# A change to a kernel

A Trainium2 kernel in raw Bass. Each change is traced through the code before it is run; then its result is given, and at the end why.

## The inputs

From the reference program:

~~~python
D_MODEL = 1024
BATCH = 1
SEQ = 2048
DEPTH = 2
RET_HEADS = 4
RET_QK_DIM = 64
RET_V_DIM = 128
RET_CHUNK = 128
MLA_HEADS = 4
MLA_Q_RANK = 384
MLA_KV_RANK = 256
MLA_NOPE_DIM = 128
MLA_ROPE_DIM = 64
MLA_V_DIM = 128
ATTN_BLOCK = 128
ROPE_DIM = 64
ROPE_BASE = 10000.0
CONV_WIDTH = D_MODEL
CONV_KERNEL = 31
EPS = 1e-6
RET_WIDTH = RET_HEADS * RET_V_DIM
MLA_WIDTH = MLA_HEADS * MLA_V_DIM
MIX_WIDTH = RET_WIDTH + MLA_WIDTH
EV_SPLITS = (RET_HEADS * RET_QK_DIM, RET_HEADS * RET_QK_DIM, RET_WIDTH, RET_WIDTH,
             MLA_Q_RANK, MLA_KV_RANK, MLA_ROPE_DIM, MLA_WIDTH)
EV_IN_WIDTH = 2 * RET_HEADS * RET_QK_DIM + 2 * RET_WIDTH + MLA_Q_RANK + MLA_KV_RANK + MLA_ROPE_DIM + MLA_WIDTH
OD_IN_WIDTH = 3 * CONV_WIDTH
N_EVEN = (DEPTH + 1) // 2
N_ODD = DEPTH // 2
kernel_name = 'hybrid_retention_mla_conformer_encoder'
~~~

The reference program's inputs, by name, type and shape:

~~~text
x: float32 [1, 2048, 1024]
c: float32 [1, 1024]
positions: int32 [1, 2048]
ada_w: float32 [2, 1024, 3072]
ada_b: float32 [2, 3072]
pre_g: float32 [2, 1024]
post_g: float32 [2, 1024]
ev_w_in: float32 [1, 1024, 2752]
ev_dec_f: float32 [1, 4]
ev_dec_b: float32 [1, 4]
ev_q_norm_g: float32 [1, 384]
ev_w_uq: float32 [1, 384, 768]
ev_kv_norm_g: float32 [1, 256]
ev_w_ukv: float32 [1, 256, 1024]
ev_w_out: float32 [1, 1024, 1024]
od_w_in: float32 [1, 1024, 3072]
od_b_in: float32 [1, 3072]
od_dw_w: float32 [1, 31, 1024]
od_dw_b: float32 [1, 1024]
od_ln_g: float32 [1, 1024]
od_ln_b: float32 [1, 1024]
od_w_out: float32 [1, 1024, 1024]
~~~

## The kernel

This version passes the check below. Parts that the changes do not touch are left out, as marked.

~~~python
import math
from contextlib import ExitStack
import concourse.bass as bass
from concourse import mybir
F32 = mybir.dt.float32
F32R = mybir.dt.float32r
I32 = mybir.dt.int32
ALU = mybir.AluOpType
ACT = mybir.ActivationFunctionType
AX = mybir.AxisListType
P = 128
D = 1024
S = 2048
NT = S // P
# ... lines 15 to 19 left out
NOPE, ROPE = 128, 64
HALF = ROPE // 2
TAPS = 31
PAD = TAPS // 2
RET_COLS = 2 * H * DK + 2 * H * DV
MLA_COLS = QR + KVR + ROPE + H * DV
SCALE = float(NOPE + ROPE) ** -0.5
BANK = 512
# ... lines 28 to 37 left out
RP_END = 2560
class Store:
    pass
LINE = 512
RESIDUE = 128
def lined_up(at):
    return at + (RESIDUE - at) % LINE
# ... lines 45 to 60 left out
def counters(nc, ctx):
# ... lines 62 to 65 left out
    def sem(name):
        taken.append(nc.alloc_semaphore(name=name))
        return taken[-1]
    ctx.callback(end)
    return sem
def open_store(nc, ctx, early):
    st = Store()
    def sb(name, shape, dt=F32):
        return ctx.enter_context(nc.sbuf_tensor(name, shape, dt))
    def sb_early(name, shape, dt=F32):
        return early.enter_context(nc.sbuf_tensor(name, shape, dt))
    st.const = sb("const", [P, C_FWD])
    st.cols = sb("cols", [P, K_END])
    st.silu_c = sb("silu_c", [P, KD])
    st.gain = sb("gain", [P, 2, KD])
    st.shift = sb("shift", [P, 2, KD])
    st.gate = [sb("gate0", [P, D])]
    st.q_w = sb("q_w", [P, H, 2])
    st.k_w = sb("k_w", [P, H, 2])
    st.c_w = sb("c_w", [P, 2, H])
# ... lines 86 to 91 stand in the diff
    st.decay = sb_early("decay", [P, H, P])
    def dram(name, shape, dt=F32):
        name = 'scratch_' + name
        return nc.dram_tensor(name, shape, dt, kind="Internal").ap()
    st.h_t = dram("h_t", [NT, P, D])
    st.ret_pack = dram("ret_pack", [NT, P, RP_END])
    st.mix = dram("mix", [S, D])
    st.q_t = dram("q_t", [H, P, S])
    st.k_t = dram("k_t", [H, P, S])
    st.qr_t = dram("qr_t", [H, ROPE, S])
    st.v = dram("v", [S, H * DV])
    st.mla_gate = dram("mla_gate", [S, H * DV])
    st.x1 = dram("x1", [S, D])
    st.conv = dram("conv", [KD, P, S])
    st.odd_gate = dram("odd_gate", [KD, P, S])
    return st
def setup(nc, st, const, cols, row, positions, turning, ada_w, layer, w, w_hi, w_raw, w_in, xt, x_pieces, xn, ps_h, spare):
    with ExitStack() as ctx:
        def sb(name, shape, dt=F32):
            return ctx.enter_context(nc.sbuf_tensor(name, shape, dt))
        sem = counters(nc, ctx)
# ... lines 113 to 127 left out
        acc = spare[:, 0:2 * D]
# ... lines 129 to 158 left out
        def _(sp):
# ... lines 160 to 164 left out
            for i, src in enumerate(x_pieces):
                sp.dma_start(xt[:, i, :], src).then_inc(x_ahead[i], 16)
# ... lines 167 to 170 left out
            for j in range(3):
                for k in range(KD // 2):
                    sp.dma_start(w_raw[:, 2 * k:2 * k + 2, j * BANK:(j + 1) * BANK],
                                 w_view[k][:, :, j * BANK:(j + 1) * BANK]).then_inc(w_in[j], 16)
# ... lines 175 to 314 left out
def project_retention(nc, st, x, xt, xn, ps_h, w_hi, w_lo, w_raw, w_in, h_hi, h_lo, pack, ahead, ada_w):
    with ExitStack() as ctx:
        def sb(name, shape, dt=F32):
            return ctx.enter_context(nc.sbuf_tensor(name, shape, dt))
        sem = counters(nc, ctx)
# ... lines 320 to 330 left out
        def bank(name):
            return ctx.enter_context(nc.psum_tensor(name, [P, BANK], F32))
# ... lines 333 to 338 left out
        x_in = [sem(f"x_in{i}") for i in range(2)]
# ... lines 340 to 405 left out
        def _(act):
# ... lines 407 to 413 left out
            def turn_out(t, s, pair):
# ... lines 415 to 417 left out
                for k in range(KD):
                    src = (ps_h0, ps_h1)[k // 4]
# ... lines 420 to 504 left out
        def _(dve):
# ... lines 506 to 528 left out
            def split_w(j):
                for k in range(2, 4):
# ... lines 531 to 533 left out
                    dve.tensor_tensor(w_lo[:, *at], w_raw[:, *at], w_hi[:, *at].bitcast(F32),
                                      ALU.subtract).then_inc(wlo_done[j], 1)
# ... lines 536 to 567 left out
        def _(pe):
# ... lines 569 to 575 left out
            def project(dst, s, c, done):
                for k in range(KD):
                    hi, lo = h_hi[s][:, k, :], h_lo[s][:, k, :]
# ... lines 579 to 582 left out
            def tile(t, s, more):
# ... lines 584 to 611 left out
                for h in range(H):
                    mm = pe.matmul(ps_kv[:, h * DV:(h + 1) * DV], kwv[:, h, :],
                                   pack[s][:, RP_V + h * DV:RP_V + (h + 1) * DV], start=True, stop=True)
# ... lines 615 to 617 left out
            tile(1, 1, True)
            with pe.Fori(1, NT // 2 - 1) as j:
                for s in range(2):
# ... lines 621 to 627 stand in the diff
        sem = counters(nc, ctx)
        def sb_twice(name, shape):
            at = (nc.sbuf_base + 31) // 32 * 32
            return sb(name, shape, F32R), nc.alloc_sbuf_tensor_at(name + "_raw", shape, F32, offset=at)
        CKV, MG = QR, QR + KVR + ROPE
# ... lines 633 to 655 left out
        rot = sb("rot", [P, H + 1, 2, HALF])
        v_sb = sb("v_sb", [P, H * DV])
        mg = sb("mg", [P, H * DV])
        def bank(name):
            return ctx.enter_context(nc.psum_tensor(name, [P, BANK], F32))
# ... lines 661 to 677 left out
        mg_done = sem("mg_done")
# ... lines 679 to 706 left out
        rot_done = sem("rot_done")
        tq_done = sem("tq_done")
        tk_done = sem("tk_done")
# ... lines 710 to 717 stand in the diff
        ukv_view = w_ukv.rearrange("(k p) n -> p k n", p=P)
        row_tiles = {n: a.rearrange("(n p) d -> n p d", p=P) for n, a in
                     (("mix", st.mix), ("v", st.v), ("mg", st.mla_gate))}
# ... lines 721 to 732 left out
        def _(sp):
# ... lines 734 to 736 left out
            def load_pack(t, s):
                hold(sp, st, mix_ready, t - 1)
                hold(sp, st, fwd_done, t - 1)
                sp.dma_start(pack[s][:], st.ret_pack[t]).then_inc(pack_in[s], 16)
            def store_turned(t, s):
                hold(sp, st, tq_out, t + 1)
                hold(sp, st, tk_out, 2 * t + 2)
                for view, b, n in ((k_view, 4, 4), (q_view, 0, 4), (qr_view, 8, 2)):
                    src = turned[s][:, b * P:(b + n) * P]
                    sp.dma_start(view[t], src.rearrange("p (b t) -> p b t", b=n)).then_inc(turned_stored[s], 16)
            def first_group():
                sp.wait_ge(mix_ready, NT - 1)
                sp.wait_ge(fwd_done, NT - 1)
                for s in range(2):
                    sp.wait_ge(turned_stored[s], 48 * 6)
                (q, qr, *ks) = early
                sp.dma_start(q[:], st.q_t[0][:, 0:BANK]).then_inc(q_in, 16)
                for half in range(2):
                    sp.dma_start(qr[half * ROPE:(half + 1) * ROPE, :], st.qr_t[0][:, 0:BANK]).then_inc(q_in, 16)
                for i, k in enumerate(ks):
                    sp.dma_start(k[:], st.k_t[0][:, i * BANK:(i + 1) * BANK]).then_inc(k_in[i], 16)
            def tile(t, s, pair):
# ... lines 759 to 768 stand in the diff
                    sp.dma_start(dst[:, 0:H * DV], src[:]).then_inc(rows_stored, 16)
            for k in range(KD // 2):
                sp.dma_start(wi_raw[:, 2 * k:2 * k + 2, LORA:], tail_view[k][:, :, RET_COLS + LORA:RET_COLS + MLA_COLS])\
                  .then_inc(tail_in[k], 16)
            sp.dma_start(ukv_raw[:], ukv_view).then_inc(ukv_in, 16)
# ... lines 774 to 782 stand in the diff
                act.wait_ge(ht_in, 16 * (t - 1))
                act.wait_ge(mg_done, t)
                act.activation(h_hi[s][:], ht[:], ACT.Copy).then_inc(hi_ready, 1)
            def turns_out(t, s, pair):
                act.wait_ge(tk_done, t + 1)
                act.wait_ge(turned_stored[s], 48 * pair)
                act.activation(turned[s][:, 4 * P:8 * P], ps_tk[:], ACT.Copy).then_inc(tk_out, 1)
                act.wait_ge(tr_done, t + 1)
                act.activation(turned[s][:, 8 * P:10 * P], ps_tr[:, 0:2 * P], ACT.Copy)
                act.activation(kr_keep[s * ROPE:(s + 1) * ROPE, bass.ds(pair * P, P)], ps_tr[0:ROPE, 2 * P:3 * P], ACT.Copy)\
                   .then_inc(tk_out, 1)
            def tile(t, s, pair):
# ... lines 795 to 804 left out
                act.activation(cn[:, QR:], ps_ckv[:, 0:KVR], ACT.Copy, scale=rstd[:, 1:2]).then_inc(cn_ready, 1)
# ... lines 806 to 809 left out
                act.wait_ge(mg_done, t + 1)
                act.wait_ge(rows_stored, 48 * t)
                act.activation(mg[:], ps_mg[:], ACT.Silu).then_inc(mg_out, 1)
                act.wait_ge(c_turned, t + 1)
                act.wait_ge(qr_done, t)
                act.activation(ct_hi[:, 0:4 * P], ps_cq[:], ACT.Copy)
# ... lines 816 to 826 stand in the diff
                    act.activation(ukv_hi[:, k, :], ukv_raw[:, k, :], ACT.Copy,
                                   scale=st.cols[:, K_KVG + k:K_KVG + k + 1]).then_inc(up_hi, 1)
                act.wait_ge(uq_in, 16)
                for k in range(QR // P):
                    act.activation(uq_hi[:, k, :], uq_raw[:, k, :], ACT.Copy,
                                   scale=st.cols[:, K_QG + k:K_QG + k + 1]).then_inc(up_hi, 1)
            act.sem_inc(hi_ready, 2)
            for k in range(KD):
                act.activation(wi_hi[:, k, 0:LORA], first_raw[:, k, :], ACT.Copy).then_inc(lora_hi, 1)
            for k in range(KD // 2):
                act.wait_ge(tail_in[k], 16)
                at = slice(2 * k, 2 * k + 2), slice(LORA, MLA_COLS)
                act.activation(wi_hi[:, *at], wi_raw[:, *at], ACT.Copy).then_inc(tail_hi, 1)
# ... lines 840 to 842 left out
        def _(pool):
            def tile(t, s, pair):
# ... lines 845 to 847 left out
                hold(pool, st, ms_ready, t + 1)
                pool.tensor_tensor(rstd[:], ms[:], st.neg_half[:, 0:2], ALU.pow).then_inc(rstd_ready, 1)
                hold(pool, st, mv_done, t + 1)
# ... lines 851 to 862 stand in the diff
                pool.tensor_tensor(wi_lo[:, *at], wi_raw[:, *at], wi_hi[:, *at].bitcast(F32), ALU.subtract).then_inc(mg_lo, 1)
            over_tiles(pool, tile)
        @block.vector
        def _(dve):
            def split_h(t, s):
                hold(dve, st, hi_ready, t + 1)
                dve.tensor_tensor(h_lo[s][:], ht[:], h_hi[s][:].bitcast(F32), ALU.subtract).then_inc(lo_ready, 1)
            def tile(t, s, pair):
# ... lines 871 to 877 left out
                dve.tensor_copy(both[DK:P, :], pack[s][DK:P, RP_ST:RP_END]).then_inc(both_ready, 1)
# ... lines 879 to 896 left out
                dve.tensor_tensor(ct_lo[:, 4 * P:5 * P], ps_ckv[:, 0:P], ct_hi[:, 4 * P:5 * P].bitcast(F32),
                                  ALU.subtract).then_inc(clo_ready, 1)
                hold(dve, st, o_done, t + 1)
                for h in range(H):
                    ins = dve.bn_stats(stats[:, h, :], ps_o[:, h * DV:(h + 1) * DV])
                ins.then_inc(stats_done, 1)
                hold(dve, st, stats_done, t + 1)
# ... lines 904 to 909 stand in the diff
                hold(dve, st, rows_stored, 48 * t)
                for h in range(H):
                    ins = dve.tensor_scalar(mixr[:, h * DV:(h + 1) * DV], ps_o[:, h * DV:(h + 1) * DV],
                                            mv[:, h, 0:1], rv[:, 1, h:h + 1], ALU.subtract, ALU.mult)
                ins.then_inc(ro_ready, 1)
                hold(dve, st, cn_ready, t + 1)
# ... lines 916 to 921 stand in the diff
                hold(dve, st, qr_done, t + 1)
                z = ps_s[:, 0:H * ROPE].rearrange("p (h f) -> p h f", f=HALF)
                rch = rc[:, 0:H].rearrange("p h a f -> p (h a) f")
# ... lines 925 to 933 left out
            def split_up():
                for k in range(KVR // P):
                    dve.wait_ge(up_hi, k + 1)
                    dve.scalar_tensor_tensor(ukv_lo[:, k, :], ukv_raw[:, k, :], st.cols[:, K_KVG + k:K_KVG + k + 1],
                                             ukv_hi[:, k, :].bitcast(F32), ALU.mult, ALU.subtract).then_inc(up_lo, 1)
                for k in range(QR // P):
                    dve.wait_ge(up_hi, KVR // P + k + 1)
                    dve.scalar_tensor_tensor(uq_lo[:, k, :], uq_raw[:, k, :], st.cols[:, K_QG + k:K_QG + k + 1],
                                             uq_hi[:, k, :].bitcast(F32), ALU.mult, ALU.subtract).then_inc(up_lo, 1)
            dve.sem_inc(lo_ready, 2)
            for k in range(KD):
                dve.wait_ge(lora_hi, k + 1)
                dve.tensor_tensor(wi_lo[:, k, 0:LORA], first_raw[:, k, :], wi_hi[:, k, 0:LORA].bitcast(F32),
                                  ALU.subtract).then_inc(lora_lo, 1)
            for k in range(KD // 2):
                at = slice(2 * k, 2 * k + 2), slice(LORA, MG)
                dve.wait_ge(tail_hi, k + 1)
                dve.tensor_tensor(wi_lo[:, *at], wi_raw[:, *at], wi_hi[:, *at].bitcast(F32), ALU.subtract).then_inc(kr_lo, 1)
            for k in range(KD // 4, KD // 2):
                at = slice(2 * k, 2 * k + 2), slice(MG, MLA_COLS)
# ... lines 954 to 959 stand in the diff
                for k in range(nk):
                    pe.matmul(dst, a_lo(k), b_hi(k), start=k == 0, stop=False)
                    pe.matmul(dst, a_hi(k), b_lo(k), start=False, stop=False)
                    mm = pe.matmul(dst, a_hi(k), b_hi(k), start=False, stop=k == nk - 1)
                mm.then_inc(done, 1)
            def in_columns(dst, s, c, n, done):
                project(dst[:, 0:n], lambda k: h_hi[s][:, k, :], lambda k: h_lo[s][:, k, :],
                        lambda k: wi_hi[:, k, c:c + n], lambda k: wi_lo[:, k, c:c + n], KD, done)
            def first_columns(s):
                for k in range(KD):
                    pe.wait_ge(lora_lo, k + 1)
                    hi, lo = h_hi[s][:, k, :], h_lo[s][:, k, :]
# ... lines 972 to 979 left out
            def turn_heads(t):
# ... lines 981 to 986 left out
                pe.wait_ge(tk_out, 2 * t)
# ... lines 988 to 994 left out
                pe.transpose(ps_tr[0:ROPE, 2 * P:3 * P], rv2[:, 2 * P:2 * P + ROPE], ident).then_inc(tr_done, 1)
            def tile(t, s, pair):
# ... lines 997 to 1022 left out
                for b in range(5):
                    src = cn[:, b * P:(b + 1) * P]
# ... lines 1025 to 1039 left out
                def up(dst, w_hi, w_lo, width, lo, n, nk, c0, done):
                    project(dst[:, 0:H * n].rearrange("p (h c) -> p h c", h=H),
                            lambda k: ct_hi[:, (c0 + k) * P:(c0 + k + 1) * P], lambda k: ct_lo[:, (c0 + k) * P:(c0 + k + 1) * P],
                            lambda k: part(w_hi, k, width, lo, n), lambda k: part(w_lo, k, width, lo, n), nk, done)
                up(ps_cq, ukv_hi, ukv_lo, NOPE + DV, 0, NOPE, KVR // P, QR // P, kn_done)
                up(ps_ckv, ukv_hi, ukv_lo, NOPE + DV, NOPE, DV, KVR // P, QR // P, v_done)
                pe.wait_ge(mg_out, t + 1)
                up(ps_mg, uq_hi, uq_lo, NOPE + ROPE, 0, NOPE, QR // P, 0, qn_done)
# ... lines 1048 to 1054 stand in the diff
        sem = counters(nc, ctx)
        QB = 4
# ... lines 1057 to 1064 stand in the diff
        q_st, qr_st, *k_st = early
        k_st.append(sb("k_st3", [P, BANK]))
        v_hi, v_lo = [sb(f"v_{x}", [P, NK, DV], F32R) for x in ("hi", "lo")]
# ... lines 1068 to 1077 stand in the diff
        v_st = [sb(f"v_st{i}", [P, QB, DV]) for i in range(QB)]
        o_t = sb("o_t", [P, GQ])
        gate = sb("gate_in", [P, QB, DV])
        ada = sb("ada2", [P, 3 * D // 2])
        mx = sb("mx", [P, QB])
        m1 = sb("m1", [P, 1])
        bias = [sb(f"bias{i}", [P, 1]) for i in range(2)]
        sums = [sb(f"sums{i}", [P, QB, QB]) for i in range(2)]
        total = sb("total", [P, QB])
        inv = [sb(f"inv{i}", [P, QB]) for i in range(2)]
        def bank(name):
            return ctx.enter_context(nc.psum_tensor(name, [P, BANK], F32))
        ps_s = [bank(f"ps_s{i}") for i in range(4)]
# ... lines 1091 to 1107 stand in the diff
        bias_ready = sem("bias_ready")
        exp_done = sem("exp_done")
        pt_done = sem("pt_done")
        pthi_done = sem("pthi_done")
# ... lines 1112 to 1125 left out
        v_view = st.v.rearrange("(q b p) (h d) -> h q p b d", p=P, b=QB, d=DV)
        q_view = st.q_t.rearrange("h p (g t) -> h g p t", t=GQ)
        qr_view = st.qr_t.rearrange("h r (g t) -> h g r t", t=GQ)
# ... lines 1129 to 1137 stand in the diff
            group(1, 1, True, True, False)
            group(2, 0, True, True, True)
            group(3, 1, True, True, True)
# ... lines 1141 to 1172 left out
        def _(sp):
            def load_k(m4, q):
                sp.dma_start(k_st[q][:], k_view[m4 // QB][q]).then_inc(k_in[q], 16)
            def load_v(m4, q):
                sp.dma_start(v_st[q][:], v_view[m4 // QB][q]).then_inc(v_in[q], 16)
            def load_q(m):
                sp.dma_start(q_st[:], q_view[m // QB][m % QB]).then_inc(q_in, 16)
                sp.dma_start(qr_st[0:ROPE, :], qr_view[m // QB][m % QB]).then_inc(q_in, 16)
                sp.dma_start(qr_st[ROPE:P, :], qr_view[m // QB][m % QB]).then_inc(q_in, 16)
            def group(n, s, score, values, write):
                if isinstance(n, int) and n == NG:
                    sp.wait_ge(s_done, 16 * NG)
                    for (k, c), arrived in zip(pieces[:KD], wo_in[:KD]):
                        sp.dma_start(w_raw[:, k, c], w_out[k * P:(k + 1) * P, c]).then_inc(arrived, 16)
                for b in range(QB):
                    if b == 0 and score and not last(n, 1):
                        if isinstance(n, int) and n == 0:
                            sp.wait_ge(qlo_first, 1)
# ... lines 1191 to 1204 left out
                    if b == 1 and write:
                        if not isinstance(n, int) or n > 2:
                            hold(sp, st, out_stored, 16 * (n - 2))
                        sp.dma_start(gate[:], gate_view[(n - 2) // QB][(n - 2) % QB]).then_inc(gate_in, 16)
                    if b == 3 and write:
                        hold(sp, st, out_ready, n - 1)
                        sp.dma_start(mix_view[(n - 2) // QB + H][(n - 2) % QB], gate[:]).then_inc(out_stored, 16)
                    if isinstance(n, int) and n == NG and b == 1:
                        for (k, c), arrived in zip(pieces[KD:], wo_in[KD:]):
                            sp.dma_start(w_raw[:, k, c], w_out[k * P:(k + 1) * P, c]).then_inc(arrived, 16)
                        sp.wait_ge(q_ready, NG)
                        sp.wait_ge(rot_ready, NG)
                        sp.wait_ge(klo_done, 4 * NG)
                        sp.wait_ge(out_stored, 16 * (NG - 3))
# ... lines 1219 to 1225 stand in the diff
            over_groups(sp, group)
        @block.scalar
        def _(act):
            def split_k(m, sl, q):
                act.wait_ge(k_in[q], 16 * (m + 1))
                act.activation(k_hi[sl][:, q * BANK:(q + 1) * BANK], k_st[q][:], ACT.Copy).then_inc(khi_done, 1)
# ... lines 1232 to 1239 left out
            def turn_hi(m, kt):
# ... lines 1241 to 1243 left out
                act.activation(pt_hi[kt % 4][:], ps_pt[kt % 2][:], ACT.Copy).then_inc(pthi_done, 1)
            def w_piece(n, b, i):
                for j in w_steps(n, b)[i:i + 1]:
# ... lines 1247 to 1252 left out
                    act.activation(w_hi[:, k, c], w_raw[:, k, c], ACT.Copy).then_inc(wohi_done, 1)
            def group(n, s, score, values, write):
                for b in range(QB):
# ... lines 1256 to 1268 left out
                    if b == 1 and write:
# ... lines 1270 to 1272 left out
                        act.activation(o_t[:], ps_o[s][:], ACT.Copy).then_inc(o_out, 1)
                    if score and not last(n, 1):
                        if values and b == 0:
                            act.wait_ge(s_done, 16 * n)
                        for q in QUARTERS[b]:
                            split_k(n + 1, 1 - s, q)
# ... lines 1279 to 1291 stand in the diff
        def _(pool):
            def split_k(m, sl, q):
                hold(pool, st, khi_done, 4 * m + q + 1)
                c = slice(q * BANK, (q + 1) * BANK)
                pool.tensor_tensor(k_lo[sl][:, c], k_st[q][:], k_hi[sl][:, c].bitcast(F32), ALU.subtract).then_inc(klo_done, 1)
            def split_v(m, q):
                hold(pool, st, vhi_done, 4 * m + q + 1)
                c = slice(q * QB, (q + 1) * QB)
                pool.tensor_tensor(v_lo[:, c, :], v_st[q][:], v_hi[:, c, :].bitcast(F32), ALU.subtract).then_inc(vlo_done, 1)
            def split_q(m, sl):
                hold(pool, st, qhi_done, m + 1)
                pool.tensor_tensor(q_lo[sl][:], q_st[:], q_hi[sl][:].bitcast(F32), ALU.subtract).then_inc(q_ready, 1)
            def group(n, s, score, values, write):
                for b in range(QB):
# ... lines 1306 to 1312 left out
                    if score and not last(n, 1):
                        if b == 1:
                            split_q(n + 1, 1 - s)
                    for j in w_steps(n, b):
# ... lines 1317 to 1324 stand in the diff
            def split_v(m, q):
                hold(dve, st, v_in[q], 16 * (m + 1))
                if not (isinstance(m, int) and m == 0):
                    hold(dve, st, pv_done, 16 * (m - 1) + 4 * q + 4)
                dve.tensor_copy(v_hi[:, q * QB:(q + 1) * QB, :], v_st[q][:]).then_inc(vhi_done, 1)
            def split_q(m, sl):
                hold(dve, st, q_in, 48 * (m + 1))
                if not (isinstance(m, int) and m < 2):
                    hold(dve, st, s_done, 16 * (m - 1))
                dve.tensor_copy(q_rot[sl][:], qr_st[:]).then_inc(rot_hi, 1)
                dve.tensor_copy(q_hi[sl][:], q_st[:]).then_inc(qhi_done, 1)
                hold(dve, st, rot_hi, m + 1)
                dve.tensor_tensor(q_rot[sl][ROPE:P, :], qr_st[ROPE:P, :], q_rot[sl][ROPE:P, :].bitcast(F32),
                                  ALU.subtract).then_inc(rot_ready, 1)
# ... lines 1339 to 1346 left out
            def turn_lo(m, kt):
                hold(dve, st, pthi_done, 16 * m + kt + 1)
                dve.tensor_tensor(pt_lo[kt % 4][:], ps_pt[kt % 2][:], pt_hi[kt % 4][:].bitcast(F32),
                                  ALU.subtract).then_inc(ptlo_done, 1)
            def group(n, s, score, values, write):
                for b in range(QB):
# ... lines 1353 to 1355 left out
                    if b == 3 and score:
                        hold(dve, st, ada_in, 16 * (n + 1))
                        half = slice(s * 3 * D // 2, (s + 1) * 3 * D // 2)
                        if isinstance(n, int) and n < 2:
                            dve.tensor_scalar(acc[:, half], ada[:], st.silu_c[:, 0:1], None, ALU.mult).then_inc(acc_done, 1)
                        else:
                            hold(dve, st, acc_done, n - 1)
                            dve.scalar_tensor_tensor(acc[:, half], ada[:], st.silu_c[:, bass.ds(n // 2, 1)],
                                                     acc[:, half], ALU.mult, ALU.add).then_inc(acc_done, 1)
# ... lines 1365 to 1386 left out
                    if b == 2 and write:
                        hold(dve, st, o_turned, n - 1)
                        hold(dve, st, gate_in, 16 * (n - 1))
                        hold(dve, st, inv_done, n - 1)
                        for qb in range(QB):
# ... lines 1392 to 1407 stand in the diff
            def scores(n, s, b, kb):
                if b == 0:
                    pe.wait_ge(klo_done, 4 * n + kb + 1)
                if isinstance(n, int) and n == 0 and b == 0:
                    pe.wait_ge(qlo_first, 1)
                    pe.wait_ge(kr_ready, 4 * kb + 4)
                if b == 0 and kb == 0:
                    pe.wait_ge(q_ready, n + 1)
                    pe.wait_ge(rot_ready, n + 1)
# ... lines 1417 to 1419 left out
                elif isinstance(n, int) and n == 1 and b == 0:
                    pe.wait_ge(exp_done, 4 * (QB - 2) + kb + 1)
# ... lines 1422 to 1429 left out
                pe.matmul(dst, q_hi[s][:, q], k_hi[s][:, k], start=False, stop=True).then_inc(s_done, 1)
# ... lines 1431 to 1482 left out
def even_out(nc, st, x, acc, h_all, w_hi, w_lo, low, high, ps_a, ps_b, xn, xt1, wp, wp_src, mix, mix_in, xt0, x_in, out_stored):
    with ExitStack() as ctx:
        def sb(name, shape, dt=F32):
            return ctx.enter_context(nc.sbuf_tensor(name, shape, dt))
        sem = counters(nc, ctx)
        xt = [xt0, xt1]
# ... lines 1489 to 1672 left out
        def _(pe):
# ... lines 1674 to 1687 left out
            def tile(t, s, pair, first, ahead):
# ... lines 1689 to 1693 left out
                for n in range(2):
                    c = slice(n * BANK, (n + 1) * BANK)
                    for k in range(KD):
                        hi, lo = m_hi[s][:, k * P:(k + 1) * P], m_lo[s][:, k * P:(k + 1) * P]
# ... lines 1698 to 1728 left out
def odd_in(nc, st, w_in, h_all, h_lo, h_hi, w_next, w_raw, w_hi, w_lo, tail, low, high, ps_a, ps_b, wp, o):
    with ExitStack() as ctx:
        def sb(name, shape, dt=F32):
            return ctx.enter_context(nc.sbuf_tensor(name, shape, dt))
        sem = counters(nc, ctx)
        TB = S // BANK
        HS = S // 2
# ... lines 1736 to 1751 left out
        for c, before in ((2, whole(G, 0)[0:3]), (3, whole(G, 0)[3:4]), (4, whole(G, 1)), (5, whole(G, 2)[0:3]),
                          (6, whole(G, 2)[3:4]), (7, whole(G, 3))):
# ... lines 1754 to 1778 left out
        acc = [ps_b[:, h * HS:(h + 1) * HS] for h in range(2)]
# ... lines 1780 to 1818 left out
        def half(a, h):
# ... lines 1820 to 1931 left out
        def _(act):
# ... lines 1933 to 1966 left out
            def high(tb, ks):
# ... lines 1968 to 2108 left out
        def _(pe):
# ... lines 2110 to 2116 left out
            for s, (i, tb) in enumerate(SLOTS):
                hi, lo = wp_hi[places[i]], wp_lo[places[i]]
# ... lines 2119 to 2148 left out
def odd_tiles(nc, ctx, st, room, soon, ps_b, out):
    o = Store()
    def at(name, offset, shape=(P, KD, P), dt=F32):
        return nc.alloc_sbuf_tensor_at(name, list(shape), dt, offset=offset)
    def sem(name):
        return ctx.enter_context(nc.semaphore(name))
# ... lines 2155 to 2161 left out
    o.xt = [at("x_o0", soon.conv_o1, (P, D)), room.take("x_o1", [P, D])]
# ... lines 2163 to 2174 left out
    o.x_in = [sem(f"xo_in{i}") for i in range(2)]
# ... lines 2176 to 2191 left out
def odd_out(nc, st, w_hi, w_lo, o, ps_a):
    with ExitStack() as ctx:
        sem = counters(nc, ctx)
        vt, gt, xt, nt, act_t, m_t, m_hi, m_lo, yn, res = o.vt, o.gt, o.xt, o.nt, o.act_t, o.m_t, o.m_hi, o.m_lo, o.yn, o.res
        stats, mv, rv, ssy, msy, ry = o.stats, o.mv, o.rv, o.ssy, o.msy, o.ry
        v_in, g_in, x_in = o.v_in, o.g_in, o.x_in
# ... lines 2198 to 2319 left out
        def _(pe):
# ... lines 2321 to 2332 left out
            def tile(t, s, pair, ahead):
# ... lines 2334 to 2344 left out
                for n in range(2):
                    c = slice(n * BANK, (n + 1) * BANK)
                    for k in range(KD):
                        if first and n == 0:
                            pe.wait_ge(o.wlo_done, k + 1)
                        hi, lo = m_hi[s][:, k, :], m_lo[s][:, k, :]
# ... lines 2351 to 2385 left out
def hybrid_trunk(nc, consts, columns, rows, positions, x, ada_w, ev_w_in, ev_w_uq, ev_w_ukv, ev_w_out,
                 od_w_in, od_w_out, out):
    with ExitStack() as ctx:
        early = ExitStack()
        st = open_store(nc, ctx, early)
        st.rows = rows
        shared, weights, raws = ExitStack(), ExitStack(), ExitStack()
        shared.enter_context(nc.sbuf_tensor("to_line", [P, (lined_up(nc.sbuf_base) - nc.sbuf_base) // 4], F32))
        h_hi = [shared.enter_context(nc.sbuf_tensor(f"h_hi{i}", [P, KD, P], F32R)) for i in range(2)]
        h_lo = [shared.enter_context(nc.sbuf_tensor(f"h_lo{i}", [P, KD, P], F32R)) for i in range(2)]
        pack = []
        for i in range(2):
            early_at = nc.sbuf_base
            pack.append(shared.enter_context(nc.sbuf_tensor(f"pack{i}", [P, RP_END], F32)))
        w1_hi_at = (nc.sbuf_base + 31) // 32 * 32
        w_hi = weights.enter_context(nc.sbuf_tensor("w1_hi", [P, KD, RET_COLS], F32R))
        w1_at = (nc.sbuf_base + 31) // 32 * 32
        w_lo = weights.enter_context(nc.sbuf_tensor("w1_lo", [P, KD, RET_COLS], F32R))
        w_raw = nc.alloc_sbuf_tensor_at("w1_raw", [P, KD, RET_COLS], F32, offset=w1_at)
        xt = weights.enter_context(nc.sbuf_tensor("xt", [P, 2, D], F32))
# ... lines 2406 to 2408 left out
        w_in = [weights.enter_context(nc.semaphore(f"w1_in{j}")) for j in range(3)]
        half = NT * HALF
        def in_w1(name, at, shape, dt=F32):
# ... lines 2412 to 2417 left out
        kr_keep = raws.enter_context(nc.sbuf_tensor("kr_keep", [P, S // 2], F32, side="right"))
        first_raw = raws.enter_context(nc.sbuf_tensor("first_raw", [P, KD, lora], F32, side="right"))
        raw_at = nc.sbuf_top
        def in_raw(name, at, shape, dt=F32):
            return nc.alloc_sbuf_tensor_at(name, shape, dt, offset=raw_at + 4 * at)
        first_view = ev_w_in.rearrange("(k p) n -> p k n", p=P)
        ahead = [(first_raw[:, k:k + 4, :], first_view[:, k:k + 4, RET_COLS:RET_COLS + lora]) for k in (0, 4)]
        project_retention(nc, st, x, xt, xn, ps_h, w_hi, w_lo, w_raw, w_in, h_hi, h_lo, pack, ahead, ada_w[0])
        weights.close()
        back_in_raw = (in_raw("ct_hi", 0, [P, 5 * P], F32R), in_raw("ct_lo", 5 * P, [P, 5 * P], F32R),
                       in_raw("kn", 10 * P, [P, H * NOPE]), in_raw("qn", 14 * P, [P, H * NOPE]),
                       [in_raw(f"turned{i}", (18 + 10 * i) * P, [P, 10 * P]) for i in range(2)])
        first_in = [nc.alloc_sbuf_tensor_at(n, [P, BANK], F32, offset=early_at + 4 * BANK * i)
# ... lines 2431 to 2437 stand in the diff
        KB = 1024
        ctx.enter_context(nc.sbuf_tensor("to_line2", [P, (lined_up(nc.sbuf_base) - nc.sbuf_base) // 4], F32))
        base = nc.sbuf_base
        with ExitStack() as modulation:
            acc = modulation.enter_context(nc.sbuf_tensor("mod_acc", [P, 3 * D], F32, side="right"))
            acc_at, end = nc.sbuf_top, nc.sbuf_top + 12 * KB
            w_raw, w_lo = [nc.alloc_sbuf_tensor_at(n, [P, KD, D], dt, offset=base) for n, dt in (("wo_raw", F32), ("wo_lo", F32R))]
            low = Room(nc, (base + 32 * KB, base + 48 * KB))
            mix = [low.take(f"mix_e{i}", [P, D]) for i in range(2)]
            xt0 = low.take("x_e0", [P, D])
# ... lines 2448 to 2454 stand in the diff
        h_all = nc.alloc_sbuf_tensor_at("h_all", [P, KD, S], F32, offset=h_at)
        st.gate.append(nc.alloc_sbuf_tensor_at("gate1", [P, D], F32, offset=after_h))
        wp = [nc.alloc_sbuf_tensor_at(n, [P, KD, P], dt, offset=after_h + at * KB)
              for n, dt, at in (("wp_raw0", F32, 8), ("wp_hi0", F32R, 4), ("wp_lo0", F32R, 8))]
        wp_src = od_w_in.rearrange("(k p) (a c m) -> a c p k m", p=P, a=3, m=P)[1][0]
        xn = nc.alloc_sbuf_tensor_at("xn_e", [P, D], F32, offset=acc_at - 4 * KB)
        xt1 = nc.alloc_sbuf_tensor_at("x_e1", [P, D], F32, offset=acc_at + 8 * KB)
        ps_a, ps_b = [ctx.enter_context(nc.psum_tensor(n, [P, 4 * BANK], F32)) for n in ("ps_a", "ps_b")]
        low = Room(nc, (low.spans[0][0], w_hi_at))
        high = Room(nc, (after_h + 12 * KB, acc_at - 4 * KB))
        tail = even_out(nc, st, x, acc, h_all, w_hi, w_lo, low, high, ps_a, ps_b, xn, xt1, wp, wp_src, mix, mix_in, xt0, x_in, out_stored)
        h_lo = nc.alloc_sbuf_tensor_at("h_left", [P, KD, S], F32R, offset=h_at)
        h_hi = nc.alloc_sbuf_tensor_at("ho_hi", [P, KD, S], F32R, offset=base)
        w_place = [P, KD, 2, D]
        w_raw = nc.alloc_sbuf_tensor_at("w_last", w_place, F32, offset=h_at)[:, :, 0, :]
        w_lo = nc.alloc_sbuf_tensor_at("w_last_lo", w_place, F32R, offset=h_at)[:, :, 0, :]
        w_hi = nc.alloc_sbuf_tensor_at("w_last_hi", w_place, F32R, offset=base)[:, :, 0, :]
        low = Room(nc, (base + 64 * KB, h_at))
        high = Room(nc, (after_h + 12 * KB, end))
# ... lines 2474 to 2499 left out
~~~

## The check

Each version is built for the chip and then run in the instruction-level simulator with its race detector on. The run must end, and the outputs must be finite and agree with the reference within bounds. A version can fail by a data race, a semaphore race, a deadlock, NaN or inf, wrong values, a read of memory that it has not written, or a refusal by the build. The simulator fills memory that was never written with NaN and refuses most reads of bytes that still belong to an earlier tile.

## Change 1, to the kernel above

~~~diff
--- before.py
+++ after.py
@@ -86,6 +86,7 @@
     st.held = ctx.enter_context(nc.semaphore("held"))
     st.neg_half = sb("neg_half", [P, 8])
     st.tail = sb("tail", [P, 8])
+    st.early_at = nc.sbuf_base
     st.cos = sb_early("cos", [P, NT, HALF])
     st.sin = sb_early("sin", [P, NT, HALF])
     st.table = sb_early("table", [P, C_END - C_FWD])
@@ -621,7 +622,7 @@
                     tile(2 * j + s, s, True)
             tile(NT - 2, 0, True)
             tile(NT - 1, 1, False)
-def project_mla(nc, st, w_in, w_uq, w_ukv, first_raw, h_hi, h_lo, pack, in_raw, kr_keep, early, k_in, q_in):
+def project_mla(nc, st, w_in, w_uq, w_ukv, first_raw, h_hi, h_lo, pack, in_raw, kr_keep, early, k_in, q_in, begun):
     with ExitStack() as ctx:
         def sb(name, shape, dt=F32):
             return ctx.enter_context(nc.sbuf_tensor(name, shape, dt))
@@ -710,8 +711,7 @@
         tr_done = sem("tr_done")
         tq_out = sem("tq_out")
         tk_out = sem("tk_out")
-        turned_stored = [sem(f"turned_stored{i}") for i in range(2)]
-        rows_stored = sem("rows_stored")
+        turned_stored, rows_stored = begun.turned_stored, begun.rows_stored
         ident = st.const[:, C_ID:C_ID + P]
         tail_view = w_in.rearrange("(k a p) n -> k p a n", p=P, a=2)
         uq_view = w_uq.rearrange("(k p) n -> p k n", p=P)
@@ -759,10 +759,10 @@
                 if not (isinstance(t, int) and t in (0, NT - 1)):
                     load_h(t + 1)
                     load_pack(t + 1, 1 - s)
+                if isinstance(t, int) and t == NT - 1:
+                    first_group()
                 if not (isinstance(t, int) and t == 0):
                     store_turned(t - 1, 1 - s)
-                if isinstance(t, int) and t == NT - 1:
-                    first_group()
                 for name, src, ready in (("mg", mg, mg_out), ("mix", mixr, mix_ready), ("v", v_sb, v_out)):
                     hold(sp, st, ready, t + 1)
                     dst = row_tiles[name][t]
@@ -774,9 +774,7 @@
             sp.dma_start(uq_raw[:], uq_view).then_inc(uq_in, 16)
             over_tiles(sp, tile)
             store_turned(NT - 1, 1)
-            for s in range(2):
-                sp.wait_ge(turned_stored[s], 48 * NT // 2)
-                sp.wait_ge(rows_stored, 48 * NT)
+            sp.wait_ge(turned_stored[0], 48 * NT // 2)
         @block.scalar
         def _(act):
             def split_h(t, s):
@@ -816,11 +814,20 @@
                 act.activation(ct_hi[:, 4 * P:5 * P], ps_ckv[:, 0:P], ACT.Copy).then_inc(chi_ready, 1)
                 if not (isinstance(t, int) and t in (0, NT - 1)):
                     split_h(t + 1, 1 - s)
+                ends = isinstance(t, int) and t == NT - 1
+                if ends:
+                    act.wait_ge(tk_out, 2 * NT - 4)
+                    kr_high(act, begun, kr_keep, 0)
+                    k_high(act, begun, early[2], k_in, 0)
                 act.wait_ge(kn_done, t + 1)
                 act.wait_ge(tk_done, t)
                 act.activation(kn[:], ps_cq[:], ACT.Copy).then_inc(kn_out, 1)
                 act.wait_ge(v_done, t + 1)
                 act.activation(v_sb[:], ps_ckv[:], ACT.Copy).then_inc(v_out, 1)
+                if ends:
+                    k_high(act, begun, early[3], k_in, 1)
+                    k_high(act, begun, early[4], k_in, 2)
+                    kr_high(act, begun, kr_keep, 1)
             def split_up():
                 act.wait_ge(ukv_in, 16)
                 for k in range(KVR // P):
@@ -851,12 +858,20 @@
                 pool.tensor_scalar(rv[:, 0, :], mv[:, :, 1], EPS, None, ALU.add).then_inc(ov_ready, 1)
                 hold(pool, st, ov_ready, t + 1)
                 pool.tensor_tensor(rv[:, 1, :], rv[:, 0, :], st.neg_half[:, 0:H], ALU.pow).then_inc(or_ready, 1)
+                ends = isinstance(t, int) and t == NT - 1
+                if ends:
+                    pool.wait_ge(mg_done, NT)
+                    k_low(pool, begun, early[2], 0)
                 hold(pool, st, ro_ready, t + 1)
                 pool.tensor_tensor(mixr[:], mixr[:], pack[s][:, RP_G:RP_G + BANK], ALU.mult).then_inc(mix_ready, 1)
+                if ends:
+                    k_low(pool, begun, early[3], 1)
                 hold(pool, st, rot_mul, 2 * t + 2)
                 hold(pool, st, tr_done, t)
                 pool.tensor_tensor(rot[:, :, 0], rc[:, :, 0], rs[:, :, 1], ALU.subtract)
                 pool.tensor_tensor(rot[:, :, 1], rc[:, :, 1], rs[:, :, 0], ALU.add).then_inc(rot_done, 1)
+                if ends:
+                    k_low(pool, begun, early[4], 2)
             for k in range(KD // 4):
                 at = slice(2 * k, 2 * k + 2), slice(MG, MLA_COLS)
                 pool.wait_ge(tail_hi, k + 1)
@@ -904,6 +919,10 @@
                 for h in range(H):
                     ins = dve.bn_aggr(mv[:, h, :], stats[:, h, :])
                 ins.then_inc(mv_done, 1)
+                ends = isinstance(t, int) and t == NT - 1
+                if ends:
+                    dve.wait_ge(mg_done, NT)
+                    kr_low(dve, begun, kr_keep, 0)
                 if not (isinstance(t, int) and t in (0, NT - 1)):
                     split_h(t + 1, 1 - s)
                 hold(dve, st, or_ready, t + 1)
@@ -916,6 +935,8 @@
                 hold(dve, st, rot_done, t)
                 dve.tensor_tensor(rc[:, H], kr[:], cos.broadcast_to([P, 2, HALF]), ALU.mult)
                 dve.tensor_tensor(rs[:, H], kr[:], sin.broadcast_to([P, 2, HALF]), ALU.mult).then_inc(rot_mul, 1)
+                if ends:
+                    q_high(dve, begun, early, q_in)
                 hold(dve, st, qn_done, t + 1)
                 hold(dve, st, tq_done, t)
                 dve.tensor_copy(qn[:], ps_mg[:]).then_inc(qn_out, 1)
@@ -954,6 +975,7 @@
                 dve.tensor_tensor(wi_lo[:, *at], wi_raw[:, *at], wi_hi[:, *at].bitcast(F32), ALU.subtract).then_inc(mg_lo, 1)
             over_tiles(dve, tile)
             turn_out(NT - 1, 1, NT // 2 - 1)
+            q_low(dve, begun, early)
         @block.tensor
         def _(pe):
             def project(dst, a_hi, a_lo, b_hi, b_lo, nk, done):
@@ -1048,7 +1070,57 @@
                 up(ps_s, uq_hi, uq_lo, NOPE + ROPE, NOPE, ROPE, QR // P, 0, qr_done)
             over_tiles(pe, tile)
             turn_heads(NT - 1)
-def attention(nc, st, ada_w, acc, kr_keep, early_at, early, k_in, q_in, w_out, w_raw, w_lo, mix, mix_in, xt, x, x_in, out_stored):
+def kr_rows(tensor, half, q, a):
+    at = tensor[half * ROPE:(half + 1) * ROPE, q * BANK:(q + 1) * BANK]
+    return at.rearrange("p (n a t) -> p n a t", a=2, t=P)[:, :, a, :]
+def kr_high(act, begun, kr_keep, q):
+    for a in range(2):
+        src = kr_keep[a * ROPE:(a + 1) * ROPE, 2 * q * P:2 * (q + 1) * P].rearrange("p (n t) -> p n t", t=P)
+        act.activation(kr_rows(begun.kr_same, 0, q, a), src, ACT.Copy).then_inc(begun.kr_hi, 1)
+        act.activation(kr_rows(begun.kr_swap, 1, q, a), src, ACT.Copy).then_inc(begun.kr_hi, 1)
+def kr_low(dve, begun, kr_keep, q):
+    for a, (tensor, rows) in enumerate(((begun.kr_same, 0), (begun.kr_swap, 1))):
+        src = kr_keep[a * ROPE:(a + 1) * ROPE, 2 * q * P:2 * (q + 1) * P].rearrange("p (n t) -> p n t", t=P)
+        dve.wait_ge(begun.kr_hi, 4 * q + 2 * a + 2)
+        high = kr_rows(tensor, rows, q, a).bitcast(F32)
+        dve.tensor_tensor(kr_rows(begun.kr_same, 1, q, a), src, high, ALU.subtract).then_inc(begun.kr_ready, 1)
+        dve.tensor_tensor(kr_rows(begun.kr_swap, 0, q, a), src, high, ALU.subtract).then_inc(begun.kr_ready, 1)
+def k_high(act, begun, k_st, k_in, q):
+    act.wait_ge(k_in[q], 16)
+    act.activation(begun.k_hi[:, q * BANK:(q + 1) * BANK], k_st[:], ACT.Copy).then_inc(begun.khi_done, 1)
+def k_low(pool, begun, k_st, q):
+    c = slice(q * BANK, (q + 1) * BANK)
+    pool.wait_ge(begun.khi_done, q + 1)
+    pool.tensor_tensor(begun.k_lo[:, c], k_st[:], begun.k_hi[:, c].bitcast(F32), ALU.subtract).then_inc(begun.klo_done, 1)
+def q_high(dve, begun, early, q_in):
+    q_st, qr_st = early[0:2]
+    dve.wait_ge(q_in, 48)
+    dve.tensor_copy(begun.q_rot[:], qr_st[:]).then_inc(begun.rot_hi, 1)
+    dve.tensor_copy(begun.q_hi[:], q_st[:]).then_inc(begun.qhi_done, 1)
+def q_low(dve, begun, early):
+    q_st, qr_st = early[0:2]
+    dve.wait_ge(begun.rot_hi, 1)
+    dve.tensor_tensor(begun.q_rot[ROPE:P, :], qr_st[ROPE:P, :], begun.q_rot[ROPE:P, :].bitcast(F32),
+                      ALU.subtract).then_inc(begun.rot_ready, 1)
+    dve.wait_ge(begun.qhi_done, 1)
+    dve.tensor_tensor(begun.q_lo[:], q_st[:], begun.q_hi[:].bitcast(F32), ALU.subtract).then_inc(begun.qlo_first, 1)
+def first_scores(nc, ctx, base, early_at):
+    KB = 1024
+    f = Store()
+    def at(name, offset, n):
+        return nc.alloc_sbuf_tensor_at(name, [P, n], F32R, offset=offset)
+    def sem(name):
+        return ctx.enter_context(nc.semaphore(name))
+    f.k_at, f.kr_at = base, early_at + 28 * KB
+    f.k_hi, f.k_lo = at("k_hi0", base + 8 * KB, S), at("k_lo0", base + 16 * KB, S)
+    f.kr_same, f.kr_swap = at("kr_same", f.kr_at, S), at("kr_swap", f.kr_at + 8 * KB, S)
+    f.q_hi, f.q_lo, f.q_rot = [at(f"q_{n}0", f.kr_at + (16 + 4 * i) * KB, BANK) for i, n in enumerate(("hi", "lo", "rot"))]
+    f.khi_done, f.klo_done, f.kr_hi, f.kr_ready, f.rot_hi, f.rot_ready, f.qhi_done, f.qlo_first = [
+        sem(n) for n in ("khi_done", "klo_done", "kr_hi", "kr_ready", "rot_hi", "rot_ready", "qhi_done", "qlo_first")]
+    f.turned_stored = [sem(f"turned_stored{i}") for i in range(2)]
+    f.rows_stored = sem("rows_stored")
+    return f
+def attention(nc, st, ada_w, acc, kr_keep, early_at, early, k_in, q_in, begun, w_out, w_raw, w_lo, mix, mix_in, xt, x, x_in, out_stored):
     with ExitStack() as ctx:
         def sb(name, shape, dt=F32):
             return ctx.enter_context(nc.sbuf_tensor(name, shape, dt))
@@ -1057,8 +1129,10 @@
         GQ = QB * P
         NG = H * S // GQ
         NK = S // P
-        k_hi = [sb(f"k_hi{i}", [P, S], F32R) for i in range(2)]
-        k_lo = [sb(f"k_lo{i}", [P, S], F32R) for i in range(2)]
+        assert nc.sbuf_base == begun.k_at
+        k1_hi = sb("k_hi1", [P, S], F32R)
+        sb("first_place", [P, 2 * S])
+        k_hi, k_lo = [begun.k_hi, k1_hi], [begun.k_lo, sb("k_lo1", [P, S], F32R)]
         sb("before_early", [P, (early_at - nc.sbuf_base) // 4])
         assert nc.sbuf_base == early_at
         sb("early_place", [P, 5 * BANK])
@@ -1068,10 +1142,12 @@
         w_hi_at = (nc.sbuf_base + 31) // 32 * 32
         w_hi = nc.alloc_sbuf_tensor_at("wo_hi", [P, KD, D], F32R, offset=w_hi_at)
         pieces = [(k, slice(n * BANK, (n + 1) * BANK)) for n in range(2) for k in range(KD)]
-        kr_same, kr_swap = [sb(f"kr_{x}", [P, S], F32R) for x in ("same", "swap")]
-        q_hi = [sb(f"q_hi{i}", [P, GQ], F32R) for i in range(2)]
-        q_lo = [sb(f"q_lo{i}", [P, GQ], F32R) for i in range(2)]
-        q_rot = [sb(f"q_rot{i}", [P, GQ], F32R) for i in range(2)]
+        assert nc.sbuf_base == begun.kr_at
+        sb("kr_place", [P, 2 * S])
+        q_hi, q_lo, q_rot = [[one] for one in (begun.q_hi, begun.q_lo, begun.q_rot)]
+        for name, pair in (("hi", q_hi), ("lo", q_lo), ("rot", q_rot)):
+            sb(f"q_{name}_place", [P, GQ])
+            pair.append(sb(f"q_{name}1", [P, GQ], F32R))
         probs = [[sb(f"probs{i}{b}", [P, S]) for b in range(QB)] for i in range(2)]
         pt_hi = [sb(f"pt_hi{i}", [P, GQ], F32R) for i in range(4)]
         pt_lo = [sb(f"pt_lo{i}", [P, GQ], F32R) for i in range(4)]
@@ -1091,17 +1167,12 @@
         ps_pt = [bank(f"ps_pt{i}") for i in range(2)]
         ps_o = [bank(f"ps_ot{i}") for i in range(2)]
         v_in = [sem(f"v_in{i}") for i in range(QB)]
-        qlo_first = sem("qlo_first")
-        khi_done = sem("khi_done")
-        klo_done = sem("klo_done")
         vhi_done = sem("vhi_done")
         vlo_done = sem("vlo_done")
-        qhi_done = sem("qhi_done")
+        khi_done, klo_done, qhi_done, qlo_first = begun.khi_done, begun.klo_done, begun.qhi_done, begun.qlo_first
+        rot_hi, rot_ready, kr_ready = begun.rot_hi, begun.rot_ready, begun.kr_ready
+        kr_same, kr_swap = begun.kr_same, begun.kr_swap
         q_ready = sem("q_ready")
-        rot_hi = sem("rot_hi")
-        rot_ready = sem("rot_ready")
-        kr_hi = sem("kr_hi")
-        kr_ready = sem("kr_ready")
         s_done = sem("scores_done")
         max_done = sem("max_done")
         m1_done = sem("m1_done")
@@ -1129,9 +1200,6 @@
         gate_view = st.mla_gate.rearrange("(g b p) (h d) -> h g p b d", p=P, b=QB, d=DV)
         mix_view = st.mix.rearrange("(g b p) (h d) -> h g p b d", p=P, b=QB, d=DV)
         ada_view = ada_w.rearrange("(k p) (a n) -> k a p n", p=P, a=2)
-        def kr_rows(tensor, half, q, a):
-            at = tensor[half * ROPE:(half + 1) * ROPE, q * BANK:(q + 1) * BANK]
-            return at.rearrange("p (n a t) -> p n a t", a=2, t=P)[:, :, a, :]
         block = ctx.enter_context(nc.Block())
         def over_groups(eng, group):
             group(0, 0, True, False, False)
@@ -1219,7 +1287,10 @@
                         for i in range(2):
                             sp.dma_start(mix[i][:], st.mix[i * P:(i + 1) * P, :]).then_inc(mix_in[i], 16)
                         sp.dma_start(xt[:], x[0:P, :]).then_inc(x_in, 16)
+            for i in range(2):
+                sp.wait_ge(begun.turned_stored[i], 48 * NT // 2)
             load_k(0, QB - 1)
+            sp.wait_ge(begun.rows_stored, 48 * NT)
             for q in range(QB):
                 sp.wait_ge(klo_done, q + 1)
                 load_k(1, q)
@@ -1279,13 +1350,8 @@
                     if turned:
                         turn_hi(turned[0], turned[1] + 2)
                     w_piece(n, b, 3)
-            for q in range(QB):
-                if q < QB - 1:
-                    split_k(0, 0, q)
-                for a in range(2):
-                    src = kr_keep[a * ROPE:(a + 1) * ROPE, 2 * q * P:2 * (q + 1) * P]
-                    act.activation(kr_rows(kr_same, 0, q, a), src.rearrange("p (n t) -> p n t", t=P), ACT.Copy).then_inc(kr_hi, 1)
-                    act.activation(kr_rows(kr_swap, 1, q, a), src.rearrange("p (n t) -> p n t", t=P), ACT.Copy).then_inc(kr_hi, 1)
+            kr_high(act, begun, kr_keep, 2)
+            kr_high(act, begun, kr_keep, 3)
             split_k(0, 0, QB - 1)
             over_groups(act, group)
         @block.gpsimd
@@ -1317,8 +1383,7 @@
                         if j % 4 != 3:
                             w_rest(pool, j)
             pool.sem_inc(q_ready, 1)
-            for q in range(QB):
-                split_k(0, 0, q)
+            split_k(0, 0, QB - 1)
             over_groups(pool, group)
         @block.vector
         def _(dve):
@@ -1392,16 +1457,8 @@
                             ins = dve.scalar_tensor_tensor(gate[:, qb, :], ps_o[s][:, qb * P:(qb + 1) * P], inv[s][:, qb:qb + 1],
                                                            gate[:, qb, :], ALU.mult, ALU.mult)
                         ins.then_inc(out_ready, 1)
-            split_q(0, 0)
-            dve.wait_ge(qhi_done, 1)
-            dve.tensor_tensor(q_lo[0][:], q_st[:], q_hi[0][:].bitcast(F32), ALU.subtract).then_inc(qlo_first, 1)
-            for q in range(QB):
-                for a, (tensor, rows) in enumerate(((kr_same, 0), (kr_swap, 1))):
-                    src = kr_keep[a * ROPE:(a + 1) * ROPE, 2 * q * P:2 * (q + 1) * P].rearrange("p (n t) -> p n t", t=P)
-                    dve.wait_ge(kr_hi, 4 * q + 2 * a + 2)
-                    high = kr_rows(tensor, rows, q, a).bitcast(F32)
-                    dve.tensor_tensor(kr_rows(kr_same, 1, q, a), src, high, ALU.subtract).then_inc(kr_ready, 1)
-                    dve.tensor_tensor(kr_rows(kr_swap, 0, q, a), src, high, ALU.subtract).then_inc(kr_ready, 1)
+            for q in range(1, QB):
+                kr_low(dve, begun, kr_keep, q)
             over_groups(dve, group)
         @block.tensor
         def _(pe):
@@ -2431,7 +2488,8 @@
                     for i, n in enumerate(("q_st", "qr_st", "k_st0", "k_st1", "k_st2"))]
         k_in = [ctx.enter_context(nc.semaphore(f"k_in{i}")) for i in range(4)]
         q_in = ctx.enter_context(nc.semaphore("q_in"))
-        project_mla(nc, st, ev_w_in, ev_w_uq, ev_w_ukv, first_raw, h_hi[::-1], h_lo[::-1], pack[::-1], back_in_raw, kr_keep, first_in, k_in, q_in)
+        begun = first_scores(nc, ctx, lined_up(st.early_at), early_at)
+        project_mla(nc, st, ev_w_in, ev_w_uq, ev_w_ukv, first_raw, h_hi[::-1], h_lo[::-1], pack[::-1], back_in_raw, kr_keep, first_in, k_in, q_in, begun)
         raws.close()
         shared.close()
         early.close()
@@ -2448,7 +2506,7 @@
             mix_in = [ctx.enter_context(nc.semaphore(f"mix_in{i}")) for i in range(2)]
             x_in = [ctx.enter_context(nc.semaphore(f"xe_in{i}")) for i in range(2)]
             out_stored = ctx.enter_context(nc.semaphore("out_stored"))
-            w_hi, w_hi_at = attention(nc, st, ada_w[1], acc, kr_keep, early_at, first_in, k_in, q_in, ev_w_out, w_raw, w_lo,
+            w_hi, w_hi_at = attention(nc, st, ada_w[1], acc, kr_keep, early_at, first_in, k_in, q_in, begun, ev_w_out, w_raw, w_lo,
                                       mix, mix_in, xt0, x, x_in[0], out_stored)
         h_at = w_hi_at + 32 * KB
         after_h = h_at + 64 * KB
~~~

### Trace

1. Hunks in order.
 - `open_store`: records `st.early_at`.
 - `project_mla`: takes `begun`. `turned_stored` and `rows_stored` now come from it.
 - SP: `first_group()` moves ahead of `store_turned(14, 0)`. The closing waits shrink to `turned_stored[0]`.
 - Act in tile 15: `kr_high(0)`, `k_high(0)`, later `k_high(1)`, `k_high(2)`, `kr_high(1)`.
 - Pool in tile 15: `k_low(0..2)`. DVE in tile 15: `kr_low(0)`, `q_high`; `q_low` after `turn_out`.
 - New helpers and `first_scores`: fixed addresses and 11 semaphores.
 - `attention`: placeholders replace allocations, semaphores are reused, SP gains the moved waits, and the three preambles keep the remaining quarters.
 - `hybrid_trunk`: creates and passes `begun`.

2. Do the fixed addresses agree in both phases? The attention base is `lined_up(nc.sbuf_base)` after `early.close()`, equal to `lined_up(st.early_at)`. `k_hi1` takes base+0..8 KB, `first_place` 8..24, `k_lo1` 24..32. `begun.k_hi` and `begun.k_lo` are at +8 and +16, inside the placeholder. From `early_at`: early place 10 KB, `k_st3` 2, `v_hi` 8, `v_lo` 8, which is 28 KB and equals `f.kr_at`. `kr_place` takes 16 KB; each q pair is 2+2 KB, so the first of each is at +16, +20, +24, as in `(16 + 4 * i) * KB`. Both asserts hold on these numbers.

3. What lies under `kr_*` and `q_*0` while `project_mla` runs? They cover `early_at`+28..54 KB. The last `early_at` is the start of `pack1`, 2560*4 = 10 KB, so this is 18..44 KB into the phase's own tiles. `MLA_COLS` is 1216, so `wi_hi` is 8*1216*4 = 38 KB and `wi_lo` another 38 KB. Their declarations are left out; if they come first, the region is all wi. Act passes `act.wait_ge(mg_done, t + 1)` at t=15 before `kr_high(0)`. DVE has `dve.wait_ge(mg_done, NT)` before `kr_low` and `q_high` follows it. The mg columns are the last of the input columns, so the wi reads should be over; the PE order itself is left out.

4. What lies under `k_hi0` and `k_lo0`? The early tables are cos 2 KB, sin 2 KB, table T, decay 2 KB, then four h tiles of 4 KB each, then `pack0`. `pack[::-1]` makes `pack0` the pack of tile 15, still live. It starts no lower than base+22 KB. Only quarters 0..2 are written in this phase, ending at `k_lo0`+6 KB = base+22 KB. Quarter 3 waits for attention. So `pack0` is untouched even at T=0. cos and sin end before base+8 KB. The h tiles are released by `mg_done` 16, which Act and Pool both wait for. If T exceeds 2 KB, part of table or decay is covered; no printed line of this phase reads them, and the left-out lines are not guessed.

5. Does the staging hold the right data in time? `first_group` waits `mix_ready` 15 and `fwd_done` 15, releasing local `pack[0]` = `pack1`, used by tile 14. It also waits `turned_stored[s]` 48*6 = 288. Three key banks need tiles 0..11, six per parity. Can stores of tiles 12 or 13 fill that count early? Act writes `turned[s]` for pair 6 only after `turned_stored[s]` reaches 48*6, and SP stores it only after `tk_out`. Their increments therefore cannot stand in for earlier ones.

6. Can moving `first_group` ahead of `store_turned(14)` block? Its waits need tile 14 results. DVE tile 14 needs `rows_stored` 48*14, issued by iteration 13. Nothing in it needs tile 15 or the store of tile 14. It ends.

7. Is there a cycle in tile 15? Act reaches `kr_high(0)` after `rows_stored` 48*15, issued in iteration 14, and after `c_turned` 16, `qr_done` 15 and its own `tk_out` 28 (tiles 0..13). Pool gives `rstd_ready` and `or_ready` before `k_low(0)`. DVE gives `clo_ready` before `kr_low(0)`. Act then issues `kr_hi` 4 and, with `k_in[0]` landed, `khi_done` 1, which frees both. Pool `k_low(1)` needs `khi_done` 2. That follows `v_done`, a PE result depending on the low parts already made, not on `mix_ready` 16 or `rot_done` 16. `q_high` waits `q_in` 48 from the same early SP group. No cycle shows.

8. Are the `kr_keep` reads ordered? Quarter 0 reads pairs 0,1 (tiles 0..3) and quarter 1 tiles 4..7, below the 14 tiles that `tk_out` 28 covers. `kr_low(0)` waits `kr_hi` 2 and 4, after the Act copies. Quarters 2 and 3 cover tiles 8..15 and run in attention, after the Block. For each `a`, `src` and `high` start at partition a*64, in the same quadrant, so the VectorE hang the Trainium skill warns of under "VectorE: DVE Perf Modes" does not arise.

9. Do the counts carry over? `khi_done`: 3, then `split_k(0, 0, 3)` makes 4; Pool brings `klo_done` to 4. `kr_hi`: 8, then 16. `kr_ready`: 4, then 12 more, and PE waits `4 * kb + 4`. `rot_hi`, `qhi_done`, `rot_ready` and `qlo_first` are each 1. `q_ready` still gets `pool.sem_inc`. Being outside `counters`, these are not ended with the first phase. SP refills `k_st[q]` after `klo_done` q+1 and q after `qlo_first`.

10. May `turned[1]` be overwritten before its store ends? `in_raw` starts at the bottom of the 20 KB `first_raw`, taking LORA as 640. `turned0` is then TOP-15..-10 KB and `turned1` TOP-10..-5. `mod_acc` is TOP-12..0. Left tiles can reach only `turned0`, whose store is still waited for at the phase end. `turned1` lies wholly under acc. Its first write waits `ada_in`, and SP issues that DMA after both `turned_stored` waits. Act finishes reading `kr_keep` before then: the DVE `kr_low` calls wait for every `kr_hi`.

11. The row stores of tile 15 are open at the boundary. Their sources `mg`, `v_sb` and `mixr` follow 76 KB of wi and 34 KB of up-weights, so about `early_at`+124 KB or more. Early attention writes are probs, at about 56..120 KB. Above them lie `pt_hi`, `pt_lo`, `v_st`, gate and ada. The DMAs there follow `sp.wait_ge(begun.rows_stored, 48 * NT)`. `pt` needs all four blocks of probabilities; DVE b=3 of group 0 waits `ada_in`, and group 1 scores need `klo_done` 5, from `load_k(1, 0)` after that wait. The exact placement of the small tiles and the first turn are left out. This is the thinnest ordering. Loads of `st.v` and the gate also follow the wait, so DRAM is ordered.

12. Does `load_k(0, 3)` read finished keys? It needs tiles 12..15, and both `turned_stored` waits for 384 stand ahead of it. `q_low` reads `q_hi` after `qhi_done` 1 and the rotated high part after `rot_hi` 1, closing the same-engine hazard.

13. Weighing: no printed line gives a certain fault. The riskiest new accesses are the tile-15 writes over wi and h, closed by the `mg_done` waits for NT, and the unfinished row stores, closed by the `rows_stored` wait in attention. The remaining risk is a data race through placement in left-out lines. The forecast is a pass.

Verdict before the run: it passes the check (chance of passing: 79 in 100).

### Result

The version passed the check. It also gave the right result on a Trainium2 chip.

## Why change 1 passed

A near version failed with a data race:

~~~text
RaceCondition: Single-core race (core 0)
WRITE(mx) without proper synchronization with prior op READ(turned0_1642) that updates turned_stored0 to 368, but this WRITE only waited on turned_stored0 >= 336 since its last clear or decrement (113 increments before that are not counted). The prior op is SDMA packets on HWDGE queue of SP (qSPDynamicHW) engines 0,1,2,3,4,5,6,7,8,9,10,11,12,13,14,15 (#215 on engine 0).
[cut]
~~~

From that version to this one:

~~~diff
--- before.py
+++ after.py
@@ -775,4 +775,5 @@
             over_tiles(sp, tile)
             store_turned(NT - 1, 1)
+            sp.wait_ge(turned_stored[0], 48 * NT // 2)
         @block.scalar
         def _(act):
~~~

The change lets the projection phase end with stores still in flight. Of its closing waits only `sp.wait_ge(turned_stored[0], 48 * NT // 2)` remains; the waits for `turned_stored[1]` and `rows_stored` move to SP in `attention`, where they hold back SP's DMAs but not DVE's first writes.

The easiest break is `turned[0]`. It lies at TOP-15 to TOP-10 KB, partly below `mod_acc` (TOP-12 to TOP), so left-side attention tiles can reach it. The near version lacks only the closing wait and fails with `WRITE(mx)` against `READ(turned0_1642)`.

Its counts fit tile 14, the eighth store on slot 0. Act's `act.wait_ge(turned_stored[s], 48 * pair)` with pair 7 gives 336. The three DMAs bring 352, 368 and 384, so 368 is the `q_view` store. Waiting for 384 at the phase end covers all three. `turned[1]`, at TOP-10 to TOP-5 KB, is wholly under `acc`, whose first write waits on `ada_in`; the SP line issuing that load is left out, so its place after the moved waits is likely.

The deciding rule is in the code and the message: an engine may overwrite memory only after the DMA reading it is known complete. The DMA page adds that only the full count of 16 per DMA means completion.

The trace in hindsight. Step 10 decided it: "Left tiles can reach only `turned0`, whose store is still waited for at the phase end". The near run shows that a left tile reaches `turned0` and that the wait is needed; the passing run shows that, with it, no other overlap raced.

Step 11 is false in "Early attention writes are probs": `mx` is an early write too. In the near run it is ordered only after 336, and it lies over `turned0`. The list of tiles above probs leaves out `mx`, `m1`, `bias` and `sums`.

Steps 3, 4, 10 and 11 lean on left-out lines: the order of the projection tiles, the table's size, the `ada_in` load and the place of `mg` and `v_sb`. The pass settles those overlaps for the simulator, and the given chip run returned the right result. The step 7 order also held.

To carry over. When a phase's closing DMA waits are moved into the next phase, place each store's source against the next phase's tiles, small statistics tiles included, and keep the wait at the boundary for any source that an engine can overwrite before the moved wait orders it.
